# A change to a kernel

A Trainium2 kernel in raw Bass. Each change is traced through the code before it is run; then its result is given, and at the end why.

## The inputs

From the reference program:

~~~python
D_MODEL = 1024
BATCH = 1
SEQ = 1024
DEPTH = 2
DEC_BATCH = 1
DEC_SEQ = 32
PAST_LEN = 256
CHUNK = 64
N_EVEN = (DEPTH + 1) // 2
N_ODD = DEPTH // 2
EPS = 1e-6
A_CHUNK = 128
A_GROUPS = 4
A_WIDTH = D_MODEL
A_GROUP_DIM = A_WIDTH // A_GROUPS
B_HEAD_DIM = 64
B_WIDTH = D_MODEL
B_HEADS = B_WIDTH // B_HEAD_DIM
B_GROUPS = 2
B_STATE = 128
B_CONV = 4
B_CONV_DIM = B_WIDTH + 2 * B_GROUPS * B_STATE
SSD_BLOCK = 128
C_HEADS = 8
C_HEAD_DIM = D_MODEL // C_HEADS
C_WIDTH = C_HEADS * C_HEAD_DIM
Q_BLOCK = 128
EVEN_IN = 3 * A_WIDTH + B_WIDTH + B_CONV_DIM + B_HEADS
EVEN_SPLITS = (A_WIDTH, 2 * A_WIDTH, 3 * A_WIDTH, 3 * A_WIDTH + B_WIDTH, 3 * A_WIDTH + B_WIDTH + B_CONV_DIM)
ODD_IN = 4 * C_WIDTH + C_HEADS
ODD_SPLITS = (C_WIDTH, 2 * C_WIDTH, 3 * C_WIDTH, 4 * C_WIDTH)
kernel_name = "hybrid_stream_gmlp_ssd_fox_step"
~~~

The reference program's inputs, by name, type and shape:

~~~text
x_prompt: float32 [1, 1024, 1024]
x_sample: float32 [1, 32, 1024]
cache_fox_k: float32 [1, 1, 256, 8, 128]
cache_fox_v: float32 [1, 1, 256, 8, 128]
cache_fox_logf: float32 [1, 1, 256, 8]
state_ssd: float32 [1, 1, 16, 64, 128]
state_conv: float32 [1, 1, 3, 1536]
norm_pre: float32 [2, 1024]
norm_post: float32 [2, 1024]
w_in_even: float32 [1, 1024, 5648]
w_out_even: float32 [1, 2048, 1024]
gmlp_ws: float32 [1, 4, 128, 128]
gmlp_bs: float32 [1, 4, 128]
gmlp_gv: float32 [1, 4, 256]
ssd_conv_w: float32 [1, 1536, 4]
ssd_conv_b: float32 [1, 1536]
ssd_dt_bias: float32 [1, 16]
ssd_a_log: float32 [1, 16]
ssd_d: float32 [1, 16]
ssd_norm_g: float32 [1, 1024]
w_in_odd: float32 [1, 1024, 4104]
fox_b_forget: float32 [1, 8]
w_out_odd: float32 [1, 1024, 1024]
fox_gq: float32 [1, 128]
fox_gk: float32 [1, 128]
~~~

## The kernel

This version passes the check below. Parts that the changes do not touch are left out, as marked.

~~~python
import concourse.bass as bass
from concourse import mybir
from contextlib import ExitStack, contextmanager
f32 = mybir.dt.float32
f32r = mybir.dt.float32r
ALU = mybir.AluOpType
ACT = mybir.ActivationFunctionType
AX = mybir.AxisListType
P = 128
D = 1024
KT = D // P
SEQ, DEC = 1024, 32
TOK = SEQ + DEC
NB = SEQ // P
CH = TOK // 3
PAST = 256
EPS = 1e-6
EVEN_IN, XBC0, DT0 = 5648, 4096, 5632
XBC_TILES = 12
HEADS_B, GROUPS_B, HP = 16, 2, 64
# ... lines 21 to 24 left out
PADW = 3 + SEQ + 3 + DEC
CONVW = PADW - 3
SAMP = 3 + SEQ + 3
KEYS = SEQ + PAST + DEC
NEG = -30000.0
NEGBIG = -1e30
W_BC, W_DT, W_XZ, W_V, W_UZ, W_OE, W_F, W_QKVZ, W_OO, W_END = 0, 4, 5, 21, 29, 45, 61, 62, 94, 102
PRE0, POST0, PRE1, POST1, GSSD, CONVB, GQ, GK, CTX = 0, 8, 16, 24, 32, 40, 52, 53, 54
N_ROWS = CTX + 36
QUADS = [(0, 4, P), (4, 4, P), (8, 1, DEC)]
def tile_no(first, per, t):
    return first, per, t
def times(w, k, add):
    first, per, t = w
    return first * k + add + per * k * t
def loads_of_slot(w):
    first, per, t = w
    if per == 1:
        assert isinstance(t, int)
        first, t = first + t, 0
    return 16 * (first // 2 + 1) + 16 * (per // 2) * t
def slot(w):
    first, per, t = w
    return (first + (t if per == 1 else 0)) % 2
class Order:
# ... lines 50 to 55 left out
    def fence(self):
        self.eng.wait_ge(self.sem, self.base + self.n)
    @contextmanager
    def loop(self, start, end, per):
        before = self.base + self.n
        with self.eng.Fori(start, end) as t:
            self.base, self.n = before - per * start + per * t, 0
            yield t
            assert self.n == per, f"the loop's body counts {self.n}, not {per}"
        self.base, self.n = before + per * (end - start), 0
def hybrid_trunk(nc, x_prompt, x_sample, cache_k, cache_v, cache_logf, state_ssd, state_conv,
# ... lines 67 to 74 left out
    def S(name):
        if name not in sems:
            sems[name] = ctx.enter_context(nc.semaphore(name))
        return sems[name]
    base = (nc.sbuf_base + 63) // 64 * 64
    end = nc.sbuf_usable_end
    BIG = KT * TOK * 4
    A_H, A_R3 = 0, 2 * BIG
    A_R4 = A_R3 + 8 * 9 * P * 4
    A_R5 = A_R4 + BIG
    A_W = A_R5 + BIG
# ... lines 86 to 92 left out
    class Region:
        def __init__(self, offset, limit):
            self.at, self.limit = offset, limit
        def __call__(self, name, shape, dt=f32):
            t = at(name, self.at, shape, dt)
            size = 4
            for s in shape[1:]:
                size *= s
            self.at += (size + 31) // 32 * 32
            assert self.at <= self.limit, (name, self.at - self.limit)
            return t
    HH = at("HH", A_H, [P, KT, TOK], f32r)
    HL = at("HL", A_H + BIG, [P, KT, TOK], f32r)
# ... lines 106 to 110 left out
    IDENT = const("IDENT", [P, P])
    ONES = const("ONES", [P, P])
    COLS = const("COLS", [P, N_ROWS])
    CONVW_SB = const("CONVW", [P, XBC_TILES, TAPS])
    DCOL = const("DCOL", [P, 8])
    small = const("small", [P, 64])
    SS, MS, RT, RR = small[:, 0:9], small[:, 9:18], small[:, 18:27], small[:, 27:36]
    DTB, AL, EAL, BF = small[:, 36:37], small[:, 37:38], small[:, 38:39], small[:, 39:40]
# ... lines 119 to 127 left out
    CT = r("CT", [P, 2, TOK])
    BTOK = r("BTOK", [P, 2, 9, P])
    CBT = r("CBT", [P, 2, 9, P])
    m_at = r.at
    M = r("M", [P, 2, 9, P])
    BT = at("BT", m_at, [P, 2, TOK])
    ACSROW = r("ACSROW", [HEADS_B, TOK])
    XR = r("XR", [P, PADW])
    ACC = r("ACC", [P, CONVW])
    rows_at = r.at
# ... lines 138 to 143 stand in the diff
    r = Region(c_phase, end - base)
    MASKT = r("MASKT", [P, P])
    CST = r("CST", [P, 6, XBC_TILES])
    SEL = r("SEL", [HEADS_B, 2, P])
    DECB = r("DECB", [P, HEADS_B, 9])
    DECR = r("DECR", [HEADS_B, HEADS_B, 9])
    TOKQ = r("TOKQ", [P, 4, 9, HEADS_B])
# ... lines 151 to 161 stand in the diff
    YA = at("YA", A_R3, [P, 8, 9 * P])
    r = Region(A_R4, A_R5)
    VG = r("VG", [P, TOK])
    GVB = r("GVB", [P, A_GROUPS, 2 * P])
    vs_at = r.at
    SQV = r("SQV", [P, 9, 2 * P])
# ... lines 168 to 209 left out
    PB = [ctx.enter_context(nc.psum_tensor(f"PB{i}", [P, 512], f32)) for i in range(8)]
# ... lines 211 to 219 left out
    def norm_chunk(n):
        c = n % 3
        if n < 3:
            return [(slice(0, CH), QT[:, c * CH:(c + 1) * CH])]
        if c < 2:
            return [(slice(0, CH), KALL[:, c * CH:(c + 1) * CH])]
        return [(slice(0, SEQ - 2 * CH), KALL[:, 2 * CH:SEQ]), (slice(SEQ - 2 * CH, CH), KALL[:, SEQ + PAST:KEYS])]
# ... lines 227 to 232 stand in the diff
        def load_w(w, src, cols=P):
            if not isinstance(w[2], int) or w[0] + w[1] * w[2] >= 2:
                sp.wait_ge(S("w_low"), times(w, 1, -1))
            sp.dma_start(WRAW[:, slot(w), :, 0:cols], src).then_inc(S(f"w_raw{slot(w)}"), 16)
        def even(col, n=P):
            return w_even[:, :, bass.ds(col, n)]
        for i, (src, rows) in enumerate([
# ... lines 240 to 247 left out
            sp.dma_start(ROWS[rows[0]:rows[0] + rows[1], :], src).then_inc(S("rows_in"), 16)
# ... lines 249 to 254 left out
        sp.dma_start(CONVW_SB[:, :, :], conv_w[0].rearrange("(t p) k -> p t k", p=P)).then_inc(S("par_in"), 16)
        sp.dma_start(DTB[0:HEADS_B, :], dt_bias[0].unsqueeze(1)).then_inc(S("par_in"), 16)
        sp.dma_start(AL[0:HEADS_B, :], a_log[0].unsqueeze(1)).then_inc(S("par_in"), 16)
        sp.dma_start(BF[0:HEADS_C, :], b_forget[0].unsqueeze(1)).then_inc(S("par_in"), 16)
        for j in range(1, 4):
            load_w(tile_no(W_BC, 1, j), even(XBC0 + (8 + j) * P))
        load_w(tile_no(W_DT, 1, 0), even(DT0, HEADS_B), HEADS_B)
        def states_out(t):
            sp.wait_ge(S("fs_out"), t + 1)
            for j, dst in enumerate((ssd_prompt, ssd_sample)):
                sp.dma_start(dst[0, 0].rearrange("(t h) p n -> t (h p) n", h=2)[t], FSO[:, j, :]) \
                    .then_inc(S("ssd_stored"), 16)
        def pair_loads(t):
            load_w(tile_no(W_XZ, 2, t), even(XBC0 + P * t))
            load_w(tile_no(W_XZ + 1, 2, t), even(3 * D + P * t))
            if not isinstance(t, int) or t > 0:
                sp.wait_ge(S("si_used"), t)
            sp.dma_start(SI[:, :], state_ssd[0, 0].rearrange("(t h) p n -> t (h p) n", h=2)[t]) \
                .then_inc(S("si_in"), 16)
        pair_loads(0)
        with sp.Fori(1, 8) as t:
            pair_loads(t)
            states_out(t - 1)
        load_w(tile_no(W_V, 1, 0), even(D))
        load_w(tile_no(W_V, 1, 1), even(D + P))
        states_out(7)
        sp.wait_ge(S("cso"), 1)
        for j, dst in enumerate((conv_prompt, conv_sample)):
            for q in range(3):
                sp.dma_start(dst[0, 0, q].rearrange("(t p) -> t p", p=P),
                             CSO[(3 * j + q) * XBC_TILES:(3 * j + q + 1) * XBC_TILES, :]).then_inc(S("conv_stored"), 16)
        sp.wait_ge(S("yb"), 8)
        sp.wait_ge(S("y_turn"), 24)
        sp.dma_start(GVB[:, :, :].rearrange("p g k -> p (g k)"),
                     gmlp_gv[0:1].rearrange("a g k -> a (g k)").broadcast_to([P, D])).then_inc(S("gv_in"), 16)
# ... lines 290 to 359 left out
        turn_moves(6, last=True)
        turn_moves(7, project=False)
# ... lines 362 to 372 left out
    def _(pool):
        order = Order(pool, S("pool_order"))
        def split_low(w):
            pool.wait_ge(S("w_high"), times(w, 1, 1))
            if not isinstance(w[2], int) or w[0] + w[1] * w[2] >= 2:
                pool.wait_ge(S("p_chunk"), times(w, 3, -3))
            pool.tensor_tensor(WL[:, slot(w), :, :], WRAW[:, slot(w), :, :], WH[:, slot(w), :, :].bitcast(f32),
                               ALU.subtract).then_inc(S("w_low"), 1)
        def split_lows(ws):
            for w in ws:
                split_low(w)
        order(pool.memset(IDENT[:, :], 0.0))
        order.fence()
        order(pool.affine_select(out=IDENT[:, :], in_=IDENT[:, :], compare_op=ALU.not_equal, fill=1.0, base=0,
                                 pattern=[[-1, P]], channel_multiplier=1))
        order(pool.memset(MASKT[:, :], 0.0))
# ... lines 389 to 399 stand in the diff
        with pool.Fori(0, 8) as n:
            split_lows([tile_no(W_OE + j, 2, n) for j in range(2)])
        split_low(tile_no(W_F, 1, 0))
        pool.wait_ge(S("h1_lo"), 8)
        order(pool.memset(MASKD[:, :], 0.0))
        order.fence()
# ... lines 406 to 409 left out
        def turn_parts(p):
            def squares(n):
                pool.wait_ge(S(f"c_read{n % 3}"), times(tile_no(W_QKVZ - 8 + (Q_ if n < 3 else K_), 4, p), 1, 1))
                if n == 0:
                    wait(pool, "n_done", 2 * p)
# ... lines 415 to 439 left out
    def _(pe):
        def mm(out, lhsT, rhs, start=True, stop=True):
            return pe.matmul(out, lhsT, rhs, start=start, stop=stop)
        def turn(out, in_):
            n = in_.shape[0]
            return pe.transpose(out, in_, IDENT[0:n, 0:n])
# ... lines 446 to 448 left out
        def project_chunk(w, u, c, hi, lo, start=True, stop=True, ready=None, ks=range(KT)):
            if c == 0:
                pe.wait_ge(S("w_low"), times(w, 1, 1))
            if start and not (isinstance(u[2], int) and u[0] + u[1] * u[2] == 0):
                pe.wait_ge(S(f"c_read{c}"), times(u, 1, 0))
            cols = slice(c * CH, (c + 1) * CH)
            for k in ks:
                if ready:
                    pe.wait_ge(S(ready), k + 1)
                wh, wl = WH[:, slot(w), k, :], WL[:, slot(w), k, :]
                mm(PB[c][:, 0:CH], wh, hi[:, k, cols], start=start and k == 0, stop=False)
                mm(PB[c][:, 0:CH], wh, lo[:, k, cols], start=False, stop=False)
                last = mm(PB[c][:, 0:CH], wl, hi[:, k, cols], start=False, stop=stop and k == KT - 1)
            if ks[-1] == KT - 1:
                last.then_inc(S("p_chunk"), 1)
        def project(w, u, hi, lo, start=True, stop=True, ready=None):
            for c in range(3):
                project_chunk(w, u, c, hi, lo, start, stop, ready if c == 0 else None)
# ... lines 467 to 470 left out
        turn(PB[3][:, P:P + 8], DEXP[:, :, :].rearrange("t j p -> t (j p)")).then_inc(S("rows_turn"), 1)
        pe.wait_ge(S("cols"), 1)
        for q, (b0, nb, rows) in enumerate(QUADS):
            pe.wait_ge(S("xn"), b0 + nb)
            for k in range(KT):
                i = q * KT + k
                if i >= 4:
                    pe.wait_ge(S("h_lo"), i - 3)
                for j in range(nb):
# ... lines 480 to 486 stand in the diff
        for g in range(GROUPS_B):
            for b0, nb, rows in QUADS:
                for what in range(2):
                    if n >= 3:
                        pe.wait_ge(S("cb_read"), n - 2)
                    bank = PB[5 + n % 3]
                    for j in range(nb):
                        cols = slice((b0 + j) * P, (b0 + j) * P + rows)
# ... lines 495 to 499 left out
                    n += 1
        pe.wait_ge(S("dt_rows"), 1)
        for i, row in enumerate((RW[0], RW[2], RW[3], ACSROW)):
            for b in range(NB + 1):
                out = PB[3] if i < 3 else PB[4]
                o = (i * 9 if i < 3 else 0) + b
# ... lines 506 to 577 stand in the diff
            vt = [tile_no(W_V + j, 2, i) for j in range(2)]
            project(vt[0], vt[0], HH, HL)
            project(vt[1], vt[1], HH, HL)
            pe.wait_ge(S("v_tok"), 6 * i)
            pe.wait_ge(S("cso"), 1)
            for j, src in enumerate((VG, UG)):
                pe.wait_ge(S("c_read2"), times(vt[j], 1, 1))
# ... lines 585 to 593 left out
        for n in range(6):
# ... lines 595 to 598 left out
            mm(PB[(3, 4, 5, 6, 7, 3)[n]][:, 0:CH], ONES[:, :], RSY[:, g, c * CH:(c + 1) * CH]).then_inc(S("gs_mm"), 1)
# ... lines 600 to 653 left out
        for b in range(NB + 1):
            cols = slice(SEQ + PAST, KEYS) if b == NB else span(b)
# ... lines 656 to 667 left out
        def nf_rows(h, c, bank):
            cols = slice(c * 512, min(KEYS, c * 512 + 512))
# ... lines 670 to 781 left out
        turn_steps(7, project=False)
# ... lines 783 to 792 left out
        for k in range(8):
            pe.wait_ge(S("x2"), k + 1)
            for q, (b0, nb, rows) in enumerate(QUADS):
                if k >= 2:
                    pe.wait_ge(S("y_tok"), 3 * (k - 2) + q + 1)
                bank, off = ((3, 4, 5), (6, 7, 0))[k % 2][q], 0
# ... lines 799 to 803 left out
    def _(act):
        def copy(out, in_, scale=1.0):
            return act.activation(out, in_, ACT.Copy, scale=scale)
        order = Order(act, S("act_order"))
        def split_high(w):
            act.wait_ge(S(f"w_raw{slot(w)}"), loads_of_slot(w))
            if not isinstance(w[2], int) or w[0] + w[1] * w[2] >= 2:
                act.wait_ge(S("p_chunk"), times(w, 3, -3))
            copy(WH[:, slot(w), :, :], WRAW[:, slot(w), :, :]).then_inc(S("w_high"), 1)
        def read_chunks(w, outs, func=ACT.Copy, rows=P):
            for c in range(3):
                act.wait_ge(S("p_chunk"), times(w, 3, c + 1))
                for i, (cols, out) in enumerate(outs[c]):
                    last = act.activation(out, PB[c][0:rows, cols], func)
                last.then_inc(S(f"c_read{c}"), 1)
        def whole(t, rows=P):
            return [[(slice(0, CH), t[0:rows, c * CH:(c + 1) * CH])] for c in range(3)]
        def parted(t, prompt0, sample0):
            two = SEQ - 2 * CH
            return [[(slice(0, CH), t[:, prompt0:prompt0 + CH])],
                    [(slice(0, CH), t[:, prompt0 + CH:prompt0 + 2 * CH])],
                    [(slice(0, two), t[:, prompt0 + 2 * CH:prompt0 + SEQ]),
                     (slice(two, CH), t[:, sample0:sample0 + DEC])]]
# ... lines 827 to 846 left out
        for q, (b0, nb, rows) in enumerate(QUADS):
            for k in range(KT):
                i = q * KT + k
                act.wait_ge(S("x_t"), i + 1)
                act.activation(HH[:, k, b0 * P:b0 * P + nb * rows], PB[3 + i % 4][:, 0:nb * rows], ACT.Copy,
                               scale=COLS[:, PRE0 + k:PRE0 + k + 1]).then_inc(S("h_hi"), 1)
        def conv_silu(n, out):
            act.wait_ge(S("conv"), n + 1)
            order(act.activation(out[:, 0:SEQ], ACC[:, 0:SEQ], ACT.Silu))
            act.activation(out[:, SEQ:TOK], ACC[:, SEQ + 3:CONVW], ACT.Silu).then_inc(S("conv_act"), 1)
        for j in range(4):
            w = tile_no(W_BC, 1, j)
            if j > 0:
                act.wait_ge(S("conv"), j)
            read_chunks(w, parted(XR, 3, SAMP))
            split_high(tile_no(W_BC, 1, j + 2))
            conv_silu(j, (BT, CT)[j // 2][:, j % 2, :])
# ... lines 864 to 869 stand in the diff
                for what in range(2):
                    act.wait_ge(S("cb_mm"), n + 1)
                    width = rows if what == 0 else P
                    dst = (CBT, BTOK)[what][0:rows, g, b0:b0 + nb, 0:width]
# ... lines 874 to 890 stand in the diff
        order(copy(TOKQ[:, 0:3, 0:NB, :], b3[:, :, 0:NB, :]))
        order(copy(TOKQ[0:DEC, 0:3, NB, :], b3[0:DEC, :, NB, :]))
# ... lines 893 to 928 stand in the diff
        act.wait_ge(S("y_turn"), 24)
        def roots(src, name, at_count, done):
            act.wait_ge(S(name), at_count)
            act.activation(src, src, ACT.Sqrt).then_inc(S(done), 1)
        def inverse_root(x, done):
            order(act.activation(x, x, ACT.Ln))
            order.fence()
            act.activation(x, x, ACT.Exp, scale=-0.5).then_inc(S(done), 1)
# ... lines 937 to 951 left out
        for k in range(8):
            act.wait_ge(S("yb_x"), k + 1)
            copy(HH[:, k, :], HX[:, k, :]).then_inc(S("hi"), 1)
        act.wait_ge(S("ya"), 8)
        for k in range(8):
            copy(YAH[:, k, :], YA[:, k, 0:TOK]).then_inc(S("ya_hi"), 1)
        with order.loop(0, 8, 0) as n:
            w0, w1 = tile_no(W_OE, 2, n), tile_no(W_OE + 1, 2, n)
# ... lines 960 to 974 left out
        read_chunks(tile_no(W_F, 1, 0), whole(FW[0], HEADS_C), rows=HEADS_C)
        split_high(tile_no(W_F + 2, 1, 0))
        log1p_exp_steps(HEADS_C, FW[2][:, :], FW[3][:, :], FW[4][:, :], FW[5][:, :], "fc", 1)
        def turn_steps(t, attend=True, project=True):
            p = t + 1
            two = SEQ - 2 * CH
            def read(i):
# ... lines 982 to 984 left out
                cols = slice(c * CH, (c + 1) * CH)
# ... lines 986 to 999 left out
                    act.wait_ge(S("c_read2"), times(tile_no(W_QKVZ - 8 + Z_, 4, p), 1, 1))
# ... lines 1001 to 1010 left out
            def probs_read(b):
                blocks = b + 1 if b < NB else 3
                for g in range(0, blocks, 4):
# ... lines 1014 to 1020 left out
                    else:
                        src = bank[:, 0:3 * P].rearrange("p (b l) -> p b l", l=P)
# ... lines 1023 to 1025 left out
            for i in range(STEPS):
# ... lines 1027 to 1060 left out
                if attend and i <= NB:
                    act.wait_ge(S("sm"), 9 * t + i + 1)
                    rows = sample_rows(i)
                    width = PAST + DEC if i == NB else (i + 1) * P
# ... lines 1065 to 1074 left out
        turn_steps(7, project=False)
# ... lines 1076 to 1091 left out
        for k in range(8):
            for q, (b0, nb, rows) in enumerate(QUADS):
                bank, off = ((3, 4, 5), (6, 7, 0))[k % 2][q], 0
# ... lines 1095 to 1100 left out
    def _(dve):
        order = Order(dve, S("dve_order"))
        def tt(out, a, b, op):
            return dve.tensor_tensor(out, a, b, op)
        def ts(out, a, s1, s2, op0, op1=ALU.bypass):
            return dve.tensor_scalar(out, a, s1, s2, op0, op1) if s2 is not None else \
                dve.tensor_scalar(out, a, s1, None, op0)
        def stt(out, a, s, b, op0, op1):
            return dve.scalar_tensor_tensor(out=out, in0=a, scalar=s, in1=b, op0=op0, op1=op1)
# ... lines 1110 to 1125 left out
        for q, (b0, nb, rows) in enumerate(QUADS):
            for k in range(KT):
                i = q * KT + k
                cols = slice(b0 * P, b0 * P + nb * rows)
# ... lines 1130 to 1132 left out
        def conv(n, tile, w):
            dve.wait_ge(S("c_read2"), times(w, 1, 1))
            if not isinstance(n, int) or n > 0:
                dve.wait_ge(S("conv_act"), n)
            past = COLS[:, CTX:CTX + 36].rearrange("p (r t) -> p r t", t=XBC_TILES)
            order(dve.tensor_copy(XR[:, 3 + SEQ:SAMP], past[:, :, tile]))
            order(dve.tensor_copy(CST[:, 0:3, tile], XR[:, SEQ:SEQ + 3]))
            order(dve.tensor_copy(CST[:, 3:6, tile], XR[:, SAMP + DEC - 3:SAMP + DEC]))
            order.fence()
            taps = CONVW_SB[:, tile, :]
            order(ts(ACC[:, :], XR[:, 0:CONVW], taps[:, 0:1], COLS[:, CONVB:CONVB + XBC_TILES][:, bass.ds(tile, 1)],
                     ALU.mult, ALU.add))
            for k in range(1, TAPS):
                order.fence()
                ins = stt(ACC[:, :], XR[:, k:k + CONVW], taps[:, k:k + 1], ACC[:, :], ALU.mult, ALU.add)
                if k < TAPS - 1:
                    order(ins)
            ins.then_inc(S("conv"), 1)
        dve.wait_ge(S("par_in"), 64)
        dve.wait_ge(S("p_chunk"), 1)
# ... lines 1153 to 1155 left out
        def log1p_exp(raw, bias, x, neg, e, w1, lg, c, name, first):
            order(ts(x, raw, bias, None, ALU.add))
            order.fence()
            order(ts(neg, x, -1.0, None, ALU.mult))
            order.fence()
            tt(neg, x, neg, ALU.min).then_inc(S(name), 1)
            dve.wait_ge(S(name + "_a"), 1)
# ... lines 1163 to 1175 stand in the diff
        log1p_exp(RW[4][:, :], DTB[0:HEADS_B, :], RW[0][:, :], RW[5][:, :], RW[6][:, :], RW[1][:, :], RW[2][:, :],
                  RW[7][:, :], "dtc", 1)
        order(stt(RW[0][:, :], RW[0][:, :], 0.0, RW[2][:, :], ALU.max, ALU.add))
        order.fence()
        dve.wait_ge(S("dtc_a"), 3)
        order(ts(RW[6][:, :], RW[0][:, :], EAL[0:HEADS_B, :], -1.0, ALU.mult, ALU.mult))
# ... lines 1182 to 1190 left out
        tt(RW[5][:, SEQ:TOK], ACSROW[:, TOK - 1:TOK].broadcast_to([HEADS_B, DEC]), ACSROW[:, SEQ:TOK], ALU.subtract) \
            .then_inc(S("dtc"), 1)
        dve.wait_ge(S("dtc_a"), 4)
        order(tt(RW[2][:, :], RW[5][:, :], RW[0][:, :], ALU.mult))
        one = IDENT[0:HEADS_B, 0:HEADS_B].unsqueeze(2)
        order(tt(DECR[:, :, 0:NB], one.broadcast_to([HEADS_B, HEADS_B, NB]),
                 RW[3][:, P - 1:SEQ:P].unsqueeze(1).broadcast_to([HEADS_B, HEADS_B, NB]), ALU.mult))
        tt(DECR[:, :, NB:NB + 1], one,
# ... lines 1199 to 1284 stand in the diff
        dve.wait_ge(S("yb"), 8)
        order(dve.memset(V[:, :, NB * P:], 0.0))
        order(dve.memset(RSY[:, :, :], 0.0))
        order.fence()
        dve.wait_ge(S("gv_in"), 48)
        for g in range(GROUPS_B):
            with order.loop(2 * g, 2 * g + 2, 9) as i:
# ... lines 1292 to 1304 left out
                ts(GSM[:, 2, 0:9], GSM[:, 0, 0:9], 1.0 / (2 * P), EPS, ALU.mult, ALU.add).then_inc(S("v_ms"), 1)
                for j in range(2):
                    yb = YB[:, 2 * i + j, :]
                    order(tt(TMP[:, :], yb, yb, ALU.mult))
                    order.fence()
                    tt(RSY[:, g, :], RSY[:, g, :], TMP[:, :], ALU.add).then_inc(S("y_sq"), 1)
# ... lines 1311 to 1371 left out
            dve.wait_ge(S("c_read2"), times(tile_no(W_OE, 1, n), 1, 1))
# ... lines 1373 to 1499 left out
        turn_steps(7, project=False)
# ... lines 1501 to 1504 left out
            dve.wait_ge(S("c_read2"), times(tile_no(W_OO - 8, 1, n), 1, 1))
# ... lines 1506 to 1538 left out
~~~

## The check

Each version is built for the chip and then run in the instruction-level simulator with its race detector on. The run must end, and the outputs must be finite and agree with the reference within bounds. A version can fail by a data race, a semaphore race, a deadlock, NaN or inf, wrong values, a read of memory that it has not written, or a refusal by the build. The simulator fills memory that was never written with NaN and refuses most reads of bytes that still belong to an earlier tile.

## Change 1, to the kernel above

~~~diff
--- before.py
+++ after.py
@@ -138,6 +138,7 @@
     XC = r("XC", [P, TOK])
     XD = r("XD", [P, 9, P])
     XW = r("XW", [P, 9, P])
+    YF = XD[:, :, :].rearrange("p b d -> p (b d)")[:, 0:TOK]
     YT = XW
     ST = r("ST", [P, 9, P])
     rows_end = r.at
@@ -151,11 +152,10 @@
     FS = r("FS", [P, 2, P])
     FSO = r("FSO", [P, 2, P])
     SI = r("SI", [P, P])
-    ZS = r("ZS", [P, TOK])
     CSO = r("CSO", [6 * XBC_TILES, P])
     r = Region(rows_at, rows_end)
     RW = [r(f"DTROW{i}", [HEADS_B, TOK]) for i in range(4)]
-    r = Region(A_R5, A_W)
+    r = Region(A_R5 + 4 * TOK * 4, A_W)
     RW += [r(f"DTROW{i}", [HEADS_B, TOK]) for i in range(4, 8)]
     YB = at("YB", A_R5, [P, 8, TOK])
     V = at("V", A_R3, [P, 8, 9 * P])
@@ -227,6 +227,9 @@
     def wait(eng, name, value):
         if not isinstance(value, int) or value > 0:
             eng.wait_ge(S(name), value)
+    PAIR_STEPS = 6
+    DECAYS = ((0, 0), (0, 1), (1, 0), (1, 1), (0, 2), (1, 2))
+    DECAYS_OF_STEP = ((0, 1), (2, 3), (4, 5))
     block = ctx.enter_context(nc.Block())
     @block.sync
     def _(sp):
@@ -389,11 +392,28 @@
         order.fence()
         pool.affine_select(out=MASKT[:, :], in_=MASKT[:, :], compare_op=ALU.is_ge, fill=NEG, base=0,
                            pattern=[[1, P]], channel_multiplier=-1).then_inc(S("masks"), 1)
-        for w in range(W_XZ):
+        for w in range(W_XZ + 4):
             split_low(tile_no(w, 1, 0))
-        with pool.Fori(0, 8) as t:
-            split_lows([tile_no(W_XZ + j, 2, t) for j in range(2)])
-        with pool.Fori(0, 4) as i:
+        def pair_parts(t, g, project=True):
+            u = t - 1
+            for n, (j, q) in enumerate(DECAYS):
+                b0, nb, rows = QUADS[q]
+                pool.wait_ge(S("mexp"), 6 * u + n + 1)
+                m = M[0:rows, j, b0:b0 + nb, 0:rows]
+                pool.tensor_tensor(m, m, CBT[0:rows, g, b0:b0 + nb, 0:rows], ALU.mult).then_inc(S("m"), 1)
+            if project:
+                split_low(tile_no(W_XZ + 2, 2, t))
+            pool.wait_ge(S("yf"), 3 * u + 3)
+            pool.wait_ge(S("c_read2"), times(tile_no(W_XZ + 1, 2, u), 1, 1))
+            pool.tensor_tensor(YB[:, u, :], YB[:, u, :], YF, ALU.mult).then_inc(S("yb"), 1)
+            if project:
+                split_low(tile_no(W_XZ + 3, 2, t))
+        with pool.Fori(1, 5) as t:
+            pair_parts(t, 0)
+        with pool.Fori(5, 8) as t:
+            pair_parts(t, 1)
+        pair_parts(8, 1, project=False)
+        with pool.Fori(1, 4) as i:
             split_lows([tile_no(W_V + j, 2, i) for j in range(2)])
         with pool.Fori(0, 8) as t:
             split_lows([tile_no(W_UZ + j, 2, t) for j in range(2)])
@@ -480,7 +500,7 @@
                     last = turn(PB[3 + i % 4][:, j * P:j * P + rows], XS[0:rows, b0 + j, k * P:(k + 1) * P])
                 last.then_inc(S("x_t"), 1)
         pe.wait_ge(S("h_lo"), 24)
-        for w in range(W_XZ):
+        for w in range(W_XZ + 2):
             project(tile_no(w, 1, 0), tile_no(w, 1, 0), HH, HL)
         pe.wait_ge(S("conv_act"), 4)
         n = 0
@@ -506,72 +526,70 @@
                 turn(out[0:sample_rows(b), o * HEADS_B:(o + 1) * HEADS_B], row[:, span(b)])
         mm(PB[4][:, 256:256 + 9 * HEADS_B], ONES[0:HEADS_B, :], DECR[:, :, :].rearrange("k h b -> k (h b)")) \
             .then_inc(S("dt_turn"), 1)
-        def pair_front(g, t):
-            pe.wait_ge(S("conv_act"), 5 + t)
-            if isinstance(t, int) and t == 0:
-                pe.wait_ge(S("tokq"), 1)
-                pe.wait_ge(S("cb_read"), 12)
-            else:
-                pe.wait_ge(S("yf"), 3 * t)
-            for q, (b0, nb, rows) in enumerate(QUADS):
-                for j in range(nb):
-                    last = turn(PB[3 + q][0:rows, j * P:(j + 1) * P], XC[:, (b0 + j) * P:(b0 + j) * P + rows])
-                last.then_inc(S("xc_turn"), 1)
-            pe.wait_ge(S("sel"), t + 1)
-            def decay_rows(n):
-                j, q = ((0, 0), (0, 1), (1, 0), (1, 1), (0, 2), (1, 2))[n]
-                if n >= 2:
-                    pe.wait_ge(S("seg"), 6 * t + n - 1)
-                b0, nb, rows = QUADS[q]
-                width = nb * rows
-                mm(PB[6 + n % 2][:, 0:width], SEL[:, j, :], ACSROW[:, b0 * P:b0 * P + width]).then_inc(S("bc"), 1)
-            decay_rows(0)
-            decay_rows(1)
-            for q, (b0, nb, rows) in enumerate(QUADS):
-                pe.wait_ge(S("xw"), 3 * t + q + 1)
-                if q == 2:
-                    pe.wait_ge(S("si_in"), 16 * t + 16)
-                    turn(PB[5][:, P:2 * P], SI[:, :]).then_inc(S("si_used"), 1)
-                for j in range(nb):
-                    last = mm(PB[3 + q][:, j * P:(j + 1) * P], BTOK[0:rows, g, b0 + j, :], XW[0:rows, b0 + j, :])
-                last.then_inc(S("ds"), 1)
-            for n in range(2, 6):
-                decay_rows(n)
-            pe.wait_ge(S("st"), t + 1)
-            turn(PB[5][:, 2 * P:3 * P], FS[:, 0, :])
-            turn(PB[5][:, 3 * P:4 * P], FS[:, 1, :]).then_inc(S("fs_turn"), 1)
-        def pair_back(g, t):
-            pe.wait_ge(S("m"), 6 * t + 6)
-            pe.wait_ge(S("fs_out"), t + 1)
-            for q, (b0, nb, rows) in enumerate(QUADS):
-                intra, state = PB[(3, 5, 7)[q]], PB[(4, 6, 7)[q]]
-                off = P if q == 2 else 0
-                for j in range(nb):
-                    b = b0 + j
-                    for i in range(2):
-                        mm(intra[0:rows, j * P + i * HP:j * P + (i + 1) * HP], M[0:rows, i, b, 0:rows],
-                           XD[0:rows, b, i * HP:(i + 1) * HP])
-                    last = mm(state[0:rows, off + j * P:off + (j + 1) * P], CT[:, g, b * P:b * P + rows], ST[:, b, :])
-                last.then_inc(S("y_mm"), 1)
-            for q, (b0, nb, rows) in enumerate(QUADS):
-                if q < 2:
-                    pe.wait_ge(S("yt"), 3 * t + (1 if q == 0 else 3))
-                for j in range(nb):
-                    last = turn(PB[3 + q][:, j * P:j * P + rows], YT[0:rows, b0 + j, :])
-                last.then_inc(S("y_turn"), 1)
-        for g in range(GROUPS_B):
-            t0 = 4 * g
-            xz = [tile_no(W_XZ + j, 2, t0) for j in range(2)]
-            project(xz[0], xz[0], HH, HL)
-            project(xz[1], xz[1], HH, HL)
-            pair_front(g, t0)
-            with pe.Fori(t0 + 1, t0 + 4) as t:
-                xz = [tile_no(W_XZ + j, 2, t) for j in range(2)]
-                project(xz[0], xz[0], HH, HL)
-                pair_back(g, t - 1)
-                project(xz[1], xz[1], HH, HL)
-                pair_front(g, t)
-            pair_back(g, t0 + 3)
+        def pair_steps(t, g, project=True):
+            u = t - 1
+            for i in range(PAIR_STEPS):
+                if project:
+                    w = tile_no(W_XZ + i // 3, 2, t)
+                    project_chunk(w, w, i % 3, HH, HL)
+                if i == 0:
+                    pe.wait_ge(S("conv_act"), 5 + u)
+                    wait(pe, "yf", 3 * u)
+                    for q, (b0, nb, rows) in enumerate(QUADS):
+                        for j in range(nb):
+                            last = turn(PB[3 + q][0:rows, j * P:(j + 1) * P], XC[:, (b0 + j) * P:(b0 + j) * P + rows])
+                        last.then_inc(S("xc_turn"), 1)
+                    pe.wait_ge(S("sel"), u + 1)
+                if i == 1:
+                    for q, (b0, nb, rows) in enumerate(QUADS):
+                        pe.wait_ge(S("xw"), 3 * u + q + 1)
+                        if q == 2:
+                            pe.wait_ge(S("si_in"), 16 * u + 16)
+                            turn(PB[5][:, P:2 * P], SI[:, :]).then_inc(S("si_used"), 1)
+                        for j in range(nb):
+                            last = mm(PB[3 + q][:, j * P:(j + 1) * P], BTOK[0:rows, g, b0 + j, :], XW[0:rows, b0 + j, :])
+                        last.then_inc(S("ds"), 1)
+                for n in DECAYS_OF_STEP[i] if i < 3 else ():
+                    j, q = DECAYS[n]
+                    if n >= 2:
+                        pe.wait_ge(S("seg"), 6 * u + n - 1)
+                    b0, nb, rows = QUADS[q]
+                    width = nb * rows
+                    mm(PB[6 + n % 2][:, 0:width], SEL[:, j, :], ACSROW[:, b0 * P:b0 * P + width]).then_inc(S("bc"), 1)
+                if i == 3:
+                    pe.wait_ge(S("st"), u + 1)
+                    turn(PB[5][:, 2 * P:3 * P], FS[:, 0, :])
+                    turn(PB[5][:, 3 * P:4 * P], FS[:, 1, :]).then_inc(S("fs_turn"), 1)
+                for q in {3: (0,), 4: (1, 2)}.get(i, ()):
+                    b0, nb, rows = QUADS[q]
+                    pe.wait_ge(S("m"), 6 * u + (3, 4, 6)[q])
+                    if q == 1:
+                        pe.wait_ge(S("seg"), 6 * u + 6)
+                    if q == 2:
+                        pe.wait_ge(S("fs_out"), u + 1)
+                    intra, state = PB[(3, 6, 5)[q]], PB[(4, 7, 5)[q]]
+                    off = P if q == 2 else 0
+                    for j in range(nb):
+                        b = b0 + j
+                        mm(state[0:rows, off + j * P:off + (j + 1) * P], CT[:, g, b * P:b * P + rows], ST[:, b, :])
+                        for k in range(2):
+                            last = mm(intra[0:rows, j * P + k * HP:j * P + (k + 1) * HP], M[0:rows, k, b, 0:rows],
+                                      XD[0:rows, b, k * HP:(k + 1) * HP])
+                    last.then_inc(S("y_mm"), 1)
+                if i == 5:
+                    for q, (b0, nb, rows) in enumerate(QUADS):
+                        if q < 2:
+                            pe.wait_ge(S("yt"), 3 * u + (1, 3)[q])
+                        for j in range(nb):
+                            last = turn(PB[3 + q][:, j * P:j * P + rows], YT[0:rows, b0 + j, :])
+                        last.then_inc(S("y_turn"), 1)
+        pe.wait_ge(S("tokq"), 1)
+        pe.wait_ge(S("cb_read"), 12)
+        with pe.Fori(1, 5) as t:
+            pair_steps(t, 0)
+        with pe.Fori(5, 8) as t:
+            pair_steps(t, 1)
+        pair_steps(8, 1, project=False)
         pe.wait_ge(S("yf"), 24)
         turn(PB[3][0:6 * XBC_TILES, 0:P], CST[:, :, :].rearrange("p r t -> p (r t)")).then_inc(S("cst_turn"), 1)
         with pe.Fori(0, 4) as i:
@@ -864,6 +882,24 @@
         w = tile_no(W_DT, 1, 0)
         read_chunks(w, whole(RW[4], HEADS_B), rows=HEADS_B)
         split_high(tile_no(W_DT + 2, 1, 0))
+        act.wait_ge(S("conv"), 4)
+        read_chunks(tile_no(W_XZ, 2, 0), parted(XR, 3, SAMP))
+        split_high(tile_no(W_XZ + 2, 2, 0))
+        def log1p_exp_steps(rows, neg, e, w1, lg, name, first):
+            act.wait_ge(S(name), first)
+            act.activation(e, neg, ACT.Exp).then_inc(S(name + "_a"), 1)
+            act.wait_ge(S(name), first + 1)
+            order(act.activation(lg, w1, ACT.Ln))
+            order.fence()
+            act.activation(neg, lg, ACT.Exp, scale=-1.0).then_inc(S(name + "_a"), 1)
+        log1p_exp_steps(HEADS_B, RW[5][:, :], RW[6][:, :], RW[1][:, :], RW[2][:, :], "dtc", 1)
+        act.wait_ge(S("par_in"), 64)
+        act.activation(EAL[0:HEADS_B, :], AL[0:HEADS_B, :], ACT.Exp).then_inc(S("dtc_a"), 1)
+        act.wait_ge(S("dtc"), 3)
+        order(act.activation(RW[5][:, :], RW[5][:, :], ACT.Exp))
+        act.activation(RW[3][:, :], ACSROW[:, :], ACT.Exp).then_inc(S("dtc_a"), 1)
+        read_chunks(tile_no(W_XZ + 1, 2, 0), whole(YB[:, 0, :]), ACT.Silu)
+        split_high(tile_no(W_XZ + 3, 2, 0))
         n = 0
         for g in range(GROUPS_B):
             for b0, nb, rows in QUADS:
@@ -874,17 +910,6 @@
                     src = PB[5 + n % 3][0:rows, 0:nb * P].rearrange("p (b c) -> p b c", c=P)[:, :, 0:width]
                     copy(dst, src).then_inc(S("cb_read"), 1)
                     n += 1
-        def log1p_exp_steps(rows, neg, e, w1, lg, name, first):
-            act.wait_ge(S(name), first)
-            act.activation(e, neg, ACT.Exp).then_inc(S(name + "_a"), 1)
-            act.wait_ge(S(name), first + 1)
-            act.activation(lg, w1, ACT.Ln).then_inc(S(name + "_a"), 1)
-        log1p_exp_steps(HEADS_B, RW[5][:, :], RW[6][:, :], RW[1][:, :], RW[2][:, :], "dtc", 1)
-        act.wait_ge(S("par_in"), 64)
-        act.activation(EAL[0:HEADS_B, :], AL[0:HEADS_B, :], ACT.Exp).then_inc(S("dtc_a"), 1)
-        act.wait_ge(S("dtc"), 3)
-        order(act.activation(RW[5][:, :], RW[5][:, :], ACT.Exp))
-        act.activation(RW[3][:, :], ACSROW[:, :], ACT.Exp).then_inc(S("dtc_a"), 1)
         act.wait_ge(S("dt_turn"), 1)
         b3 = PB[3][:, 0:3 * 9 * HEADS_B].rearrange("p (q b h) -> p q b h", q=3, h=HEADS_B)
         b4 = PB[4][:, 0:9 * HEADS_B].rearrange("p (b h) -> p b h", h=HEADS_B)
@@ -893,36 +918,41 @@
         order(copy(TOKQ[:, 3, 0:NB, :], b4[:, 0:NB, :]))
         order(copy(TOKQ[0:DEC, 3, NB, :], b4[0:DEC, NB, :]))
         copy(DECB[:, :, :].rearrange("p h b -> p (h b)"), PB[4][:, 256:256 + 9 * HEADS_B]).then_inc(S("tokq"), 1)
-        def read_x(t):
-            act.wait_ge(S("conv"), 4 + t)
-            read_chunks(tile_no(W_XZ, 2, t), parted(XR, 3, SAMP))
-            split_high(tile_no(W_XZ + 2, 2, t))
-        def read_gate(t):
-            if isinstance(t, int) and t == 0:
-                act.wait_ge(S("dt_rows"), 1)
-                act.wait_ge(S("dt_turn"), 1)
-            else:
-                act.wait_ge(S("yb"), t)
-            conv_silu(4 + t, XC)
-            read_chunks(tile_no(W_XZ + 1, 2, t), whole(ZS), ACT.Silu)
-            split_high(tile_no(W_XZ + 3, 2, t))
-        def front(t):
-            for n, (j, q) in enumerate(((0, 0), (0, 1), (1, 0), (1, 1), (0, 2), (1, 2))):
-                b0, nb, rows = QUADS[q]
-                act.wait_ge(S("seg"), 6 * t + n + 1)
-                m = M[0:rows, j, b0:b0 + nb, 0:rows]
-                act.activation(m, m, ACT.Exp).then_inc(S("mexp"), 1)
-            act.wait_ge(S("fs_turn"), t + 1)
-            if not isinstance(t, int) or t > 0:
-                act.wait_ge(S("ssd_stored"), 32 * t)
-            copy(FSO[:, :, :].rearrange("p j n -> p (j n)"), PB[5][:, 2 * P:4 * P]).then_inc(S("fs_out"), 1)
-        read_x(0)
-        read_gate(0)
-        front(0)
+        def pair_steps(t, project=True):
+            u = t - 1
+            for i in range(PAIR_STEPS):
+                c = i % 3
+                w = tile_no(W_XZ + i // 3, 2, t)
+                if project:
+                    if i == 0:
+                        act.wait_ge(S("conv"), 4 + t)
+                    act.wait_ge(S("p_chunk"), times(w, 3, c + 1))
+                    if i < 3:
+                        for cols, out in parted(XR, 3, SAMP)[c]:
+                            last = copy(out, PB[c][:, cols])
+                    else:
+                        last = act.activation(YB[:, t, c * CH:(c + 1) * CH], PB[c][:, 0:CH], ACT.Silu)
+                    last.then_inc(S(f"c_read{c}"), 1)
+                    if c == 2:
+                        split_high(tile_no(W_XZ + 2 + i // 3, 2, t))
+                for n in DECAYS_OF_STEP[i] if i < 3 else ():
+                    j, q = DECAYS[n]
+                    b0, nb, rows = QUADS[q]
+                    act.wait_ge(S("seg"), 6 * u + n + 1)
+                    m = M[0:rows, j, b0:b0 + nb, 0:rows]
+                    act.activation(m, m, ACT.Exp).then_inc(S("mexp"), 1)
+                if i == 3:
+                    act.wait_ge(S("fs_turn"), u + 1)
+                    wait(act, "ssd_stored", 32 * u)
+                    copy(FSO[:, :, :].rearrange("p j n -> p (j n)"), PB[5][:, 2 * P:4 * P]).then_inc(S("fs_out"), 1)
+                if project and i == 5:
+                    act.wait_ge(S("yf"), 3 * t)
+                    conv_silu(4 + t, XC)
+        act.wait_ge(S("dt_rows"), 1)
+        conv_silu(4, XC)
         with order.loop(1, 8, 1) as t:
-            read_x(t)
-            read_gate(t)
-            front(t)
+            pair_steps(t)
+        pair_steps(8, project=False)
         act.wait_ge(S("cst_turn"), 1)
         copy(CSO[:, :], PB[3][0:6 * XBC_TILES, 0:P]).then_inc(S("cso"), 1)
         act.wait_ge(S("yb"), 8)
@@ -1163,13 +1193,12 @@
             ts(w1, e, 1.0, None, ALU.add).then_inc(S(name), 1)
             dve.wait_ge(S(name), 2)
             order(ts(c, w1, -1.0, None, ALU.add))
-            order(dve.reciprocal(neg, w1))
             order.fence()
             order(tt(c, e, c, ALU.subtract))
             order.fence()
+            dve.wait_ge(S(name + "_a"), 2)
             order(tt(c, c, neg, ALU.mult))
             order.fence()
-            dve.wait_ge(S(name + "_a"), 2)
             order(tt(lg, lg, c, ALU.add))
             order.fence()
         dve.wait_ge(S("c_read2"), W_DT + 1)
@@ -1199,86 +1228,78 @@
            RW[3][:, TOK - 1:TOK].unsqueeze(1).broadcast_to([HEADS_B, HEADS_B, 1]), ALU.mult).then_inc(S("dt_rows"), 1)
         def heads_of(q, t, b0, nb, rows):
             return TOKQ[0:rows, q, b0:b0 + nb, bass.ds(2 * t, 2)].unsqueeze(3).broadcast_to([rows, nb, 2, HP])
-        def front(g, t):
-            if not isinstance(t, int) or t > 0:
-                dve.wait_ge(S("bc"), 6 * t)
-            if isinstance(t, int) and t == 0:
-                dve.wait_ge(S("tokq"), 1)
-            order(ts(SEL[:, 0, :], ONES[0:HEADS_B, :], IDENT[0:HEADS_B, bass.ds(2 * t, 1)], None, ALU.mult))
-            ts(SEL[:, 1, :], ONES[0:HEADS_B, :], IDENT[0:HEADS_B, bass.ds(2 * t + 1, 1)], None, ALU.mult) \
-                .then_inc(S("sel"), 1)
-            for q, (b0, nb, rows) in enumerate(QUADS):
-                dve.wait_ge(S("xc_turn"), 3 * t + q + 1)
-                src = PB[3 + q][0:rows, 0:nb * P].rearrange("p (b j d) -> p b j d", j=2, d=HP)
-                for i, dst in enumerate((XD, XW)):
-                    last = tt(dst[0:rows, b0:b0 + nb, :].rearrange("p b (j d) -> p b j d", j=2), src,
-                              heads_of(i, t, b0, nb, rows), ALU.mult)
-                last.then_inc(S("xw"), 1)
-            def decays(n):
-                j, q = ((0, 0), (0, 1), (1, 0), (1, 1), (0, 2), (1, 2))[n]
-                b0, nb, rows = QUADS[q]
-                dve.wait_ge(S("bc"), 6 * t + n + 1)
-                for i in range(nb):
-                    last = stt(M[0:rows, j, b0 + i, 0:rows], PB[6 + n % 2][0:rows, i * P:i * P + rows],
-                               TOKQ[0:rows, 3, b0 + i, bass.ds(2 * t + j, 1)], MASKT[0:rows, 0:rows],
-                               ALU.subtract, ALU.min)
-                last.then_inc(S("seg"), 1)
-            decays(0)
-            decays(1)
-            dve.wait_ge(S("ds"), 3 * t + 3)
-            if not isinstance(t, int) or t > 0:
-                dve.wait_ge(S("fs_turn"), t)
-            order(dve.memset(ST[:, 0, :], 0.0))
-            order(dve.tensor_copy(ST[:, 1, :], PB[3][:, 0:P]))
-            dve.wait_ge(S("si_used"), t + 1)
-            order(dve.tensor_copy(ST[:, NB, :], PB[5][:, P:2 * P]))
-            for b in range(1, NB + 1):
-                order.fence()
-                dst = ST[:, b + 1, :] if b < NB - 1 else FS[:, b - NB + 1, :]
-                new = PB[3 + b // 4][:, (b % 4) * P:(b % 4 + 1) * P]
-                for i in range(2):
-                    cols = slice(i * HP, (i + 1) * HP)
-                    ins = stt(dst[:, cols], ST[:, b, cols], DECB[:, bass.ds(2 * t + i, 1), b:b + 1].rearrange("p a b -> p (a b)"),
-                              new[:, cols], ALU.mult, ALU.add)
-                    if b < NB or i == 0:
-                        order(ins)
-            ins.then_inc(S("st"), 1)
-            for n in range(2, 6):
-                decays(n)
-            for n, (j, q) in enumerate(((0, 0), (0, 1), (1, 0), (1, 1), (0, 2), (1, 2))):
-                b0, nb, rows = QUADS[q]
-                dve.wait_ge(S("mexp"), 6 * t + n + 1)
-                m = M[0:rows, j, b0:b0 + nb, 0:rows]
-                tt(m, m, CBT[0:rows, g, b0:b0 + nb, 0:rows], ALU.mult).then_inc(S("m"), 1)
-        def back(t):
-            for q, (b0, nb, rows) in enumerate(QUADS):
-                intra, state = PB[(3, 5, 7)[q]], PB[(4, 6, 7)[q]]
-                off = P if q == 2 else 0
-                dve.wait_ge(S("y_mm"), 3 * t + q + 1)
-                yt = YT[0:rows, b0:b0 + nb, :]
-                order(tt(yt.rearrange("p b (j d) -> p b j d", j=2),
-                         state[0:rows, off:off + nb * P].rearrange("p (b j d) -> p b j d", j=2, d=HP),
-                         heads_of(2, t, b0, nb, rows), ALU.mult))
-                order.fence()
-                tt(yt, yt, intra[0:rows, 0:nb * P].rearrange("p (b d) -> p b d", d=P), ALU.add).then_inc(S("yt"), 1)
-            for q, (b0, nb, rows) in enumerate(QUADS):
-                cols = slice(b0 * P, b0 * P + nb * rows)
-                dve.wait_ge(S("y_turn"), 3 * t + q + 1)
-                stt(YB[:, t, cols], XC[:, cols], DCOL[:, bass.ds(t, 1)], PB[3 + q][:, 0:nb * rows], ALU.mult, ALU.add) \
-                    .then_inc(S("yf"), 1)
-            dve.wait_ge(S("yf"), 3 * t + 3)
-            dve.wait_ge(S("c_read2"), times(tile_no(W_XZ + 1, 2, t), 1, 1))
-            tt(YB[:, t, :], YB[:, t, :], ZS[:, :], ALU.mult).then_inc(S("yb"), 1)
-        PAIR = 28
-        for g in range(GROUPS_B):
-            t0 = 4 * g
-            conv(4 + t0, t0, tile_no(W_XZ, 2, t0))
-            front(g, t0)
-            with order.loop(t0 + 1, t0 + 4, PAIR) as t:
-                back(t - 1)
-                conv(4 + t, t, tile_no(W_XZ, 2, t))
-                front(g, t)
-            back(t0 + 3)
+        def decays(u, n):
+            j, q = DECAYS[n]
+            b0, nb, rows = QUADS[q]
+            dve.wait_ge(S("bc"), 6 * u + n + 1)
+            for i in range(nb):
+                last = stt(M[0:rows, j, b0 + i, 0:rows], PB[6 + n % 2][0:rows, i * P:i * P + rows],
+                           TOKQ[0:rows, 3, b0 + i, bass.ds(2 * u + j, 1)], MASKT[0:rows, 0:rows],
+                           ALU.subtract, ALU.min)
+            last.then_inc(S("seg"), 1)
+        def pair_steps(t, project=True):
+            u = t - 1
+            for i in range(PAIR_STEPS):
+                if i == 0:
+                    wait(dve, "bc", 6 * u)
+                    order(ts(SEL[:, 0, :], ONES[0:HEADS_B, :], IDENT[0:HEADS_B, bass.ds(2 * u, 1)], None, ALU.mult))
+                    ts(SEL[:, 1, :], ONES[0:HEADS_B, :], IDENT[0:HEADS_B, bass.ds(2 * u + 1, 1)], None, ALU.mult) \
+                        .then_inc(S("sel"), 1)
+                    wait(dve, "yb", u)
+                    for q, (b0, nb, rows) in enumerate(QUADS):
+                        dve.wait_ge(S("xc_turn"), 3 * u + q + 1)
+                        src = PB[3 + q][0:rows, 0:nb * P].rearrange("p (b j d) -> p b j d", j=2, d=HP)
+                        for k, dst in enumerate((XD, XW)):
+                            last = tt(dst[0:rows, b0:b0 + nb, :].rearrange("p b (j d) -> p b j d", j=2), src,
+                                      heads_of(k, u, b0, nb, rows), ALU.mult)
+                        last.then_inc(S("xw"), 1)
+                for n in DECAYS_OF_STEP[i] if i < 2 else ():
+                    decays(u, n)
+                if i == 1:
+                    dve.wait_ge(S("ds"), 3 * u + 3)
+                    wait(dve, "fs_turn", u)
+                    order(dve.memset(ST[:, 0, :], 0.0))
+                    order(dve.tensor_copy(ST[:, 1, :], PB[3][:, 0:P]))
+                    dve.wait_ge(S("si_used"), u + 1)
+                    order(dve.tensor_copy(ST[:, NB, :], PB[5][:, P:2 * P]))
+                    for b in range(1, NB + 1):
+                        order.fence()
+                        dst = ST[:, b + 1, :] if b < NB - 1 else FS[:, b - NB + 1, :]
+                        new = PB[3 + b // 4][:, (b % 4) * P:(b % 4 + 1) * P]
+                        for k in range(2):
+                            cols = slice(k * HP, (k + 1) * HP)
+                            decay = DECB[:, bass.ds(2 * u + k, 1), b:b + 1].rearrange("p a b -> p (a b)")
+                            ins = stt(dst[:, cols], ST[:, b, cols], decay, new[:, cols], ALU.mult, ALU.add)
+                            if b < NB or k == 0:
+                                order(ins)
+                    ins.then_inc(S("st"), 1)
+                    decays(u, 4)
+                    decays(u, 5)
+                if project and i == 3:
+                    conv(4 + t, t, tile_no(W_XZ, 2, t))
+                if i == 4:
+                    for q, (b0, nb, rows) in enumerate(QUADS):
+                        intra, state = PB[(3, 6, 5)[q]], PB[(4, 7, 5)[q]]
+                        off = P if q == 2 else 0
+                        dve.wait_ge(S("y_mm"), 3 * u + q + 1)
+                        yt = YT[0:rows, b0:b0 + nb, :]
+                        order(tt(yt.rearrange("p b (j d) -> p b j d", j=2),
+                                 state[0:rows, off:off + nb * P].rearrange("p (b j d) -> p b j d", j=2, d=HP),
+                                 heads_of(2, u, b0, nb, rows), ALU.mult))
+                        order.fence()
+                        tt(yt, yt, intra[0:rows, 0:nb * P].rearrange("p (b d) -> p b d", d=P), ALU.add) \
+                            .then_inc(S("yt"), 1)
+                if i == 5:
+                    for q, (b0, nb, rows) in enumerate(QUADS):
+                        cols = slice(b0 * P, b0 * P + nb * rows)
+                        dve.wait_ge(S("y_turn"), 3 * u + q + 1)
+                        stt(YF[:, cols], XC[:, cols], DCOL[:, bass.ds(u, 1)], PB[3 + q][:, 0:nb * rows],
+                            ALU.mult, ALU.add).then_inc(S("yf"), 1)
+        conv(4, 0, tile_no(W_XZ, 2, 0))
+        dve.wait_ge(S("tokq"), 1)
+        with order.loop(1, 8, 28) as t:
+            pair_steps(t)
+        pair_steps(8, project=False)
         dve.wait_ge(S("cso"), 1)
         dve.wait_ge(S("ssd_stored"), 256)
         dve.wait_ge(S("conv_stored"), 96)
~~~

### Trace

1. Hunks in order.
 - Layout: adds `YF`, an alias of XD's first TOK columns. Drops `ZS`. Moves RW[4..7] to `A_R5 + 4 * TOK * 4`.
 - Constants: `PAIR_STEPS`, `DECAYS`, `DECAYS_OF_STEP`, placed before the block.
 - Pool: takes over the M·CBT products (`m`) and the gate product (`yb`), and splits lows for tiles 0..8 ahead, then 9 onwards per trip.
 - PE: projects tiles 0..6 ahead. Trips t = 1..7 interleave projection of pair t with the SSD of pair u = t-1; `pair_steps(8, 1, project=False)` runs the SSD of pair 7 alone. Banks for y become (3,4), (6,7), (5,5).
 - ACT: reads tiles 5 and 6 early, with the gate going into `YB[:, 0, :]`. Then it runs `pair_steps`, with `fs_out` at step 3.
 - DVE: the reciprocal becomes ACT's Exp(-Ln). It gets its own `pair_steps`.
 - The sync queue's body is not in the diff. `pair_loads` and `states_out` stay as printed.

2. RW[4..7] move. Each is 1056*4 = 4224 bytes, a multiple of 32, so four take 16896 bytes. From A_R5+16896 they end at A_R5+33792 = A_W, which is exactly the limit. Could the early write of `YB[:, 0, :]` hit them? They now lie over YB planes 4..7, and plane 0 is free of them. Plane 4 is first written at t = 4, after ACT's `act.wait_ge(S("dt_rows"), 1)`. No overlap.

3. log1p change. ACT's first Exp reads neg and signals `_a` = 1. DVE waits for that, then raises the name to 2. ACT does Ln, fences, and writes neg with `_a` = 2. DVE's `dve.wait_ge(S(name + "_a"), 2)` now precedes `tt(c, c, neg, ALU.mult)`. The value exp(-ln w1) equals 1/w1, on a small correction term. Later `dtc_a` counts of 3 (EAL) and 4 (RW[3]) still match. This closes.

4. Tiles ahead of the loop. Tile 5 is `tile_no(W_XZ, 2, 0)` and tile 6 is the gate. ACT waits `conv` 4 before refilling XR, so the reads of XR by conv(3) are over. `split_high` of tile 7 waits `p_chunk` 21-3 = 18, which is tiles 0..5 done. `split_high` of tile 8 waits 21, which is tiles 0..6. PE projects exactly 0..6 before the C·B matmuls. Pool's `range(W_XZ + 4)` splits lows for 0..8. Loads of 7 and 8 are `pair_loads(1)`, which waits only `w_low` 6 and 7 before issuing them. This supply is sound.

5. YF over XD. DVE writes YF after `y_turn` 3u+1. PE issues those turns in step 5, after all intra matmuls of steps 3 and 4, and the Trainium skill states that matmuls start and complete in program order. The next XD write follows `wait(dve, "yb", u)`, which Pool raises after its read of YF. XC is refilled only after `act.wait_ge(S("yf"), 3 * t)`. Both reuses are ordered.

6. DVE's loop count: 1 for SEL; 3 plus 15 for the states; 6 in conv (three copies, the first tap, two middle taps); 3 in step 4. The sum is 28, matching `order.loop(1, 8, 28)`. ACT's loop has one ordered instruction, in `conv_silu`, and its `per` is 1. The builder assertion holds for both.

7. Banks in trip t = 1, steps 0 to 2. PE's turns into PB[3..5] follow `tokq` and `cb_read` 12. The `ds` matmuls overwrite PB[3+q] after `xw` 3u+q+1. Decay n ≥ 2 waits `seg` 6u+n-1, which is DVE's read of the same bank by n-2. The two banks 6 and 7 alternate cleanly.

8. Is the weight feed still live inside the loop? The sync queue runs:
 `pair_loads(t)` then `states_out(t - 1)`, for t from 1.
 At t = 1 it loads tiles 5+2 = 7 and 8, waits `si_used` 1, loads SI, then enters states_out(0) with `sp.wait_ge(S("fs_out"), t + 1)`, that is `fs_out` ≥ 1. Tile 9 is loaded only by pair_loads(2), after that wait.

9. ACT in trip t = 1, u = 0, project true. Steps 0 and 1 read chunks of tile 7 and exponentiate decays 0..3. At i = 2, c = 2, after the chunk read, comes
 `split_high(tile_no(W_XZ + 2 + i // 3, 2, t))`.
 With i // 3 = 0 this is 5+2+2·1 = tile 9, slot 1. Its first wait is `w_raw1` ≥ `loads_of_slot((7, 2, 1))` = 16·(7//2+1) + 16·1·1 = 64+16 = 80. Slot 1 has received tiles 1, 3, 5, 7, which gives 64. The value 80 needs the load of tile 9.

10. Who raises `fs_out` to 1? Only ACT's `copy(FSO..., PB[5]...).then_inc(S("fs_out"), 1)` under `if i == 3`, later in the same trip. No `fs_out` is given before the loop any more: the removed `front(0)` gave the first one before `read_x(1)` asked for tile 9. So ACT waits for tile 9's load, sync waits for `fs_out` 1 before issuing that load, and `fs_out` 1 stands behind ACT's wait in ACT's own stream.

11. Could another queue break the circle? The printed `w_raw` increment is in sync's `load_w`, and the printed W_XZ loads are all in `pair_loads`. Pool cannot help: after the fourth product it waits `mexp` 5, which ACT issues after the blocked split (decays 4 and 5 come after `if c == 2`). PE could reach step 3 and DVE could deliver `st`, but neither raises `fs_out` or `w_raw1`. The lines left out of the sync body fall outside this part of the stream. The circle stands on any schedule.

12. Remaining places. PE's `wait_ge(S("m"), 6u + (3, 4, 6)[q])` follows the DECAYS order: q = 0 needs items 0 and 2, so 3; q = 1 needs 1 and 3, so 4; q = 2 needs 6. Pool's operands M, CBT, YB and YF are all SBUF, which suits an engine that cannot reach PSUM. `fs_out` before the q = 2 write into PB[5] protects ACT's read. No earlier fault appears there.

13. Weighing. Everything before the first trip and its first two steps is ordered and the build-time counts agree. The first trip then stops for certain: ACT at `w_raw1` ≥ 80, sync at `fs_out` ≥ 1. The forecast is a deadlock.

Verdict before the run: it deadlocks (chance of passing: 3 in 100).

### Result

The version deadlocked.

~~~text
DeadlockException: Deadlock detected!
simulate(): machine quiescent with 6 timeline(s) still parked — deadlock:
  Core 0: ACT waits for SP, SP waits for ACT.
  The program has branches, so an instruction said to be still to come may never run.
  Core 0: ACT is stuck at I-5262 (EventSemaphore, just before kernel.py:824): w_raw1 (Sem112) is 64 and must be >= 80. SP I-196 (DMACopy, kernel.py:239) adds 16 on each pass of its loop, and SP is stuck in that loop at I-8147; 14 more instructions would add to it.
  Core 0: SP is stuck at I-8147 (FusedRegOps, just before kernel.py:268): fs_out (Sem116) is 0 and must be >= 1. ACT I-5286 (Activation, kernel.py:824) would add 1, but comes 11 instructions after I-5262, where ACT is stuck; 1 more instruction would add to it.
  Core 0: PL is stuck at I-595 (TensorTensor, kernel.py:403): mexp (Sem143) is 4 and must be >= 5. ACT I-5235 (Activation, kernel.py:943) adds 1 on each pass of its loop, and ACT is stuck in that loop at I-5262; 11 more instructions would add to it.
  Core 0: DVE is stuck at I-8308 (FusedRegOps, just before kernel.py:1134): y_mm (Sem172) is 2 and must be >= 3. PE I-1836 (Matmult, kernel.py:462) adds 1 on each pass of its loop, and PE is stuck in that loop at I-1879; 8 more instructions would add to it.
  Core 0: PE is stuck at I-1879 (EventSemaphore, just before kernel.py:462): m (Sem144) is 4 and must be >= 6. PL I-579 (TensorTensor, kernel.py:403) adds 1 on each pass of its loop, and PL is stuck in that loop at I-595; 17 more instructions would add to it.
~~~

## Trying a fix

Steps 8 to 10 found it: ACT holds at `w_raw1` 64 of 80, SP at `fs_out` 0 of 1. A repair must issue each next pair's weights, tiles 21 and 22 included, before waiting for the current states; delaying `states_out` by one pair does both.

~~~diff
--- before.py
+++ after.py
@@ -276,9 +276,11 @@
                 .then_inc(S("si_in"), 16)
         pair_loads(0)
-        with sp.Fori(1, 8) as t:
+        pair_loads(1)
+        with sp.Fori(2, 8) as t:
             pair_loads(t)
-            states_out(t - 1)
+            states_out(t - 2)
         load_w(tile_no(W_V, 1, 0), even(D))
         load_w(tile_no(W_V, 1, 1), even(D + P))
+        states_out(6)
         states_out(7)
         sp.wait_ge(S("cso"), 1)
~~~

Tile 9 now follows `si_used` 1, which PE gives in step 1 of trip 1. In general, the loads for ACT's trip t stand behind `fs_out` t-1, raised a trip earlier, and `ssd_stored` 32(t-1) still arrives in time for step 3. All eight stores remain. The SI load now precedes the store of the pair two back, but `si_used` needs no later store. Later trips and the hand-over to W_V ran nowhere yet, so a hidden fault remains possible. Chance of passing: 85 in 100.

The patched version passed the check.

The run confirms the circle and its cure: tile 9's load no longer stands behind `fs_out` 1, and the loop ran to the hand-over at tiles 21 and 22, though not on a chip. No wait is added or removed. The stores of pair t - 2 are now issued only after `si_used` t; the failing version placed them behind `si_used` t - 1. The delay inside the loop and the store moved behind it were tested only together. The try's "must" is too strong. ACT splits only the first tile of each next pair (9, 11 and so on to 21) before its `fs_out` copy; the second, tile 22 included, is split in step 5, after that copy. Moving the first split behind the `fs_out` copy would also open this circle, though that was not tried.

## Why change 1 failed

Two in-order queues deadlock when each stands at a wait and the signal that the other needs comes only behind that wait; the order of waits and signals in the code decides the case. Before the change, `front(0)` raised the first `fs_out` before `read_x(1)` asked for tile 9, so the store could stand in front of that load. A chip would hang too: the Trainium skill's page on debugging hangs lists unsatisfiable semaphore waits as a cause. Neither version was run on a chip.

The trace in hindsight. The forecast was right. Steps 8 to 10 decided it and hold, and step 11's reading of Pool, that it waits for `mexp` 5 after four products, is confirmed by the message. Step 6 takes its two middle taps from TAPS, whose line is left out; B_CONV = 4 and the total of 28 support it. The conclusions of steps 2, 3, 5 and 12, that no fault lies there, are supported by the patched version, which passed and alters only the sync queue.

To carry over. When a change moves waits or signals on one queue, as a software pipeline shifted by a trip does, recheck the queues that feed it, unchanged ones included: for the first, a middle and the last trip, list which signal each wait needs and what the queue that gives it waits for first.
